# A change to a kernel

A Trainium2 kernel in Tile for eight cores. Each change is traced through the code before it is run; then its result is given, and at the end why.

## The inputs

From the reference program:

~~~python
D_MODEL = 1024
BATCH = 1
SEQ = 1024
DEPTH = 1
CHUNK = 64
POOL_WINDOWS = (2, 4, 8, 16)
POOL_GROUP = 64
D_POOL = POOL_GROUP * len(POOL_WINDOWS)
N_HEADS = 8
HEAD_DIM = 64
D_ATTN = N_HEADS * HEAD_DIM
N_PREV_CHUNKS = 8
BAND = (N_PREV_CHUNKS + 1) * CHUNK
REL_CLIP = 128
N_REL = 2 * REL_CLIP + 1
D_CONV = 256
CONV_WIDTH = 31
D_FF = 4 * D_MODEL
N_BRANCH = 3
IN_SIZES = (D_POOL, D_ATTN, D_ATTN, D_ATTN, 2 * D_CONV, N_BRANCH * D_MODEL)
IN_SPLITS = tuple(int(v) for v in np.cumsum(IN_SIZES)[:-1])
D_IN = int(sum(IN_SIZES))
ALPHA = (2.0 * DEPTH) ** 0.25
BETA = (8.0 * DEPTH) ** -0.25
LN_EPS = 1e-5
NEG_INF = -1e30
kernel_name = "hybrid_chunk_causal_pool_attn_conv_block"
_drawn_inputs = setup_float32
def setup_float32(seed: int = 0) -> dict:
    key = jax.random.key(0)
    ks = jax.random.split(key, 26)
    L, D = DEPTH, D_MODEL
    def nrm(k, shape, scale):
        return jax.random.normal(k, shape, jnp.float32) * scale
    return {
        'x': nrm(ks[0], (BATCH, SEQ, D), 1.0),
        'c': nrm(ks[1], (BATCH, D), 1.0),
        'w_ada': nrm(ks[2], (L, D, 6 * D), 0.5 * D ** -0.5),
        'b_ada': nrm(ks[3], (L, 6 * D), 0.02),
        'w_in': nrm(ks[4], (L, D, D_IN), D ** -0.5),
        'b_gate': nrm(ks[5], (L, N_BRANCH * D), 0.1),
        'w_pool': nrm(ks[6], (L, len(POOL_WINDOWS), POOL_GROUP, POOL_GROUP), POOL_GROUP ** -0.5),
        'pool_scale': 1.0 + nrm(ks[7], (L, D_POOL), 0.1),
        'rel_bias': nrm(ks[8], (L, N_HEADS, N_REL), 0.1),
        'conv_w': nrm(ks[9], (L, CONV_WIDTH, D_CONV), CONV_WIDTH ** -0.5),
        'conv_b': nrm(ks[10], (L, D_CONV), 0.02),
        'conv_ln_g': 1.0 + nrm(ks[11], (L, D_CONV), 0.05),
        'conv_ln_b': nrm(ks[12], (L, D_CONV), 0.02),
        'w_br_pool': nrm(ks[13], (L, D_POOL, D), BETA * D_POOL ** -0.5),
        'w_br_attn': nrm(ks[14], (L, D_ATTN, D), BETA * D_ATTN ** -0.5),
        'w_br_conv': nrm(ks[15], (L, D_CONV, D), BETA * D_CONV ** -0.5),
        'w_o': nrm(ks[16], (L, D, D), BETA * D ** -0.5),
        'ln_mix_g': 1.0 + nrm(ks[17], (L, D), 0.05),
        'ln_mix_b': nrm(ks[18], (L, D), 0.02),
        'w_ff1': nrm(ks[19], (L, D, D_FF), D ** -0.5),
        'b_ff1': nrm(ks[20], (L, D_FF), 0.02),
        'w_ff2': nrm(ks[21], (L, D_FF, D), BETA * D_FF ** -0.5),
        'b_ff2': nrm(ks[22], (L, D), 0.02),
        'ln_ff_g': 1.0 + nrm(ks[23], (L, D), 0.05),
        'ln_ff_b': nrm(ks[24], (L, D), 0.02),
    }
def setup_float32(seed=0):
    import zlib
    import numpy as np
    out = dict(_drawn_inputs(seed))
    spreads = {}
    factors = {'b_ada': 3.627,
     'b_gate': 8.0,
     'pool_scale': 8.0,
     'rel_bias': 31.624,
     'conv_b': 8.0,
     'conv_ln_g': 34.385,
     'conv_ln_b': 64.0,
     'w_br_attn': 3.407,
     'ln_mix_b': 2.924,
     'b_ff1': 8.0,
     'b_ff2': 8.0,
     'ln_ff_b': 2.849}
    for name, (base, spread) in spreads.items():
        noise = np.random.default_rng([zlib.crc32(name.encode()), seed]).standard_normal(out[name].shape)
        drawn = base * np.exp(spread * noise) if base else spread * noise
        out[name] = __import__('jax').numpy.asarray(drawn.astype(out[name].dtype))
    for name, factor in factors.items():
        out[name] = (out[name] * factor).astype(out[name].dtype)
    return out
def setup_inputs():
    return {k: jnp.asarray(v).astype(jnp.bfloat16) for k, v in setup_float32(0).items()}
~~~

## The kernel

This version passes the check below.

~~~python
from contextlib import ExitStack
import numpy as np
import concourse.bass as bass
from concourse import mybir
BF = mybir.dt.bfloat16
F32 = mybir.dt.float32
I32 = mybir.dt.int32
ALU = mybir.AluOpType
ACT = mybir.ActivationFunctionType
ALPHA = 2.0 ** 0.25
EPS = 1e-5
C8 = ("core_a", "core_b", "hbm")
KB = 1024
RSQ = (1.93119314, -1.36475455, 0.43356914)
def input_shard_spec():
    return {
        "c": (None, C8),
        "w_ada": (None, C8, None),
        "rel_bias": (None, C8, None),
        "w_br_pool": (None, None, C8),
        "w_br_attn": (None, None, C8),
        "w_br_conv": (None, None, C8),
    }
def kernel(tc, ins, outs):
    nc = tc.nc
    import ml_dtypes
    bf = ml_dtypes.bfloat16
    G = [list(range(8))]
    def sync_after(inst, dep):
        tc.add_manual_dep(inst.ins, dep.ins.name, mybir.DependencyInfo(mybir.DependencyClass.Sync, mybir.DependencyReason.DATA), reason="order of loads")
    cnt = np.zeros((8, 128, 2, 16), np.float32)
    for r in range(8):
        for tl in range(2):
            for p in range(128):
                w = (2, 4, 8, 16)[tl * 2 + p // 64]
                for t in range(16):
                    cnt[r, p, tl, t] = 1.0 / (min(t + 1, w) if r == 0 else w)
    msk = np.ones((8, 128, 1), np.float32)
    msk[0] = 0.0
    cnt = np.concatenate([cnt.reshape(8, 128, 32), msk], axis=2)
    idf = np.concatenate([np.eye(128), np.eye(128)[::-1]], axis=1).astype(bf)
    ident_d = nc.inline_tensor(idf, name="c_ident")
    cnt_d = nc.inline_tensor(cnt, name="c_cnt")
    w_in = ins["w_in"]
    with (
        tc.sbuf_pool(name="map", bufs=1) as mp,
        tc.sbuf_pool(name="sm", bufs=1) as sm,
        tc.sbuf_pool(name="wk", bufs=2) as wk,
        tc.psum_pool(name="ps2", bufs=2) as ps2,
        tc.psum_pool(name="ps1", bufs=4) as ps1,
        ExitStack() as es,
    ):
        def M(name, shape, off, dt=BF):
            return mp.tile(shape, dt, name=name, offset=int(off * KB))
        def pb2(shape, dt=F32):
            return ps2.tile(shape, dt, name="b2", tag="b2")
        def pb1(shape, dt=F32):
            return ps1.tile(shape, dt, name="b1", tag="b1")
        wf1 = [None] * 8
        wf2 = [None] * 8
        wada = M("wada", [128, 6144], 56)
        wcp = M("wcp", [128, 8, 768], 68)
        UTr = [M(f"UTr{i}", [128, 8, 4, 128], 80 + 8 * i) for i in range(2)]
        dgs = M("dgs", [128, 2, 31, 128], 96)
        qT = M("qT", [128, 1024], 112)
        kT = M("kT", [128, 1024], 114)
        V = M("V", [128, 8, 128], 116)
        B = M("B", [128, 640], 118, F32)
        snegs = [M(f"sneg{i}", [128, 640], 120.5 + 2.5 * i, F32) for i in range(2)]
        Ps = [M(f"P{i}", [128, 640], 125.5 + 1.25 * i) for i in range(2)]
        UTm = M("UTm", [128, 8, 1024], 128)
        wg = M("wg", [128, 8, 3, 128], 144)
        gt = [[M(f"gt{b}{n}", [128, 512], 150 + b + 3 * n) for n in range(2)] for b in range(3)]
        ms = [M(f"m{b}", [128, 512], 156 + b) for b in range(3)]
        x_sb = M("x_sb", [128, 1024], 128)
        xn = M("xn", [128, 1024], 130)
        xo = sm.tile([128, 1024], BF, name="xo")
        uTr = M("uTr", [128, 8, 128], 156)
        wqk = M("wqk", [128, 8, 128], 150)
        wv = M("wv", [128, 8, 64], 152)
        uw = M("uw", [128, 8, 160], 153)
        h2 = M("h2", [128, 2, 160], 176)
        sg = M("sg", [128, 2, 160], 176.625, F32)
        xp = M("xp", [128, 2, 160], 177.875, F32)
        s2 = M("s2", [128, 2, 160], 179.125, F32)
        s4 = M("s4", [128, 2, 160], 180.375, F32)
        s8 = M("s8", [128, 160], 181.625, F32)
        s16 = M("s16", [128, 160], 182.25, F32)
        pt = M("pt", [128, 2, 128], 182.875, F32)
        pp = M("pp", [128, 2, 128], 183.875)
        hc = M("hc", [128, 2, 128], 184.375)
        cn = M("cn", [128, 256], 184.875)
        st_ = M("st_", [128, 2, 128], 185.375, F32)
        sy = M("sy", [128, 2, 128], 186.375, F32)
        PCm = M("PCm", [128, 4, 128], 187.375)
        PTs = [M(f"PT{i}", [128, 640], 86 + 1.25 * i) for i in range(2)]
        wo = M("wo", [128, 8, 1024], 40)
        MAPEND = 188.375
        es.enter_context(tc.manual_schedule())
        pid = nc.sync.partition_id()
        pidp = nc.gpsimd.partition_id()
        c_sb = sm.tile([128, 1], BF, name="c_sb")
        nc.scalar.dma_start(out=c_sb[:], in_=ins["c"][0, :].rearrange("(p o) -> p o", o=1))
        idt = sm.tile([128, 256], BF, name="idt")
        nc.scalar.dma_start(out=idt[:], in_=ident_d[:, :])
        ident = idt[:, 0:128]
        flip = idt[:, 128:256]
        nc.sync.dma_start(out=x_sb[:], in_=ins["x"][0, bass.ds(pid * 128, 128), :])
        cw_sb = sm.tile([31, 256], BF, name="cw_sb")
        nc.scalar.dma_start(out=cw_sb[:], in_=ins["conv_w"][0, :, :])
        nc.scalar.dma_start(out=wada[:, 0:2048], in_=ins["w_ada"][0, :, 0:2048])
        rows1 = sm.tile([48, 128], BF, name="rows1")
        nc.scalar.dma_start(out=rows1[:], in_=ins["b_ada"][0, :].rearrange("(r p) -> r p", p=128))
        h = pid * 64
        for dst, off in ((wqk[:, :, 0:64], 256), (wqk[:, :, 64:128], 768), (wv[:], 1280)):
            nc.sync.dma_start(out=dst, in_=w_in[0, :, bass.ds(h + off, 64)].rearrange("(k p) c -> p k c", p=128))
        rb = ins["rel_bias"]
        ext = nc.dram_tensor("relext", [1, 512], BF)
        HK = sm.tile([128, 4, 128], BF, name="HK")
        tcol = sm.tile([128, 1], BF, name="tcol")
        def hank(t, off, sp, n=128):
            v = t[0:1, off:off + 1]
            return bass.AP(v.tensor, v.offset, [[sp, 128], [1, n]])
        rb2 = rb[0, :, :]
        nc.gpsimd.dma_start(out=ext[0:1, 0:257], in_=rb2)
        nc.gpsimd.dma_start(out=ext[0:1, 257:512].rearrange("o (j e) -> o j e", e=1), in_=bass.AP(rb2.tensor, rb2[0:1, 256:257].offset, [[257, 1], [0, 255], [1, 1]]))
        nc.gpsimd.dma_start(out=HK[:, 0, :], in_=hank(rb2, 1, 1))
        nc.gpsimd.dma_start(out=tcol[:], in_=hank(rb2, 256, 0, 1))
        mhalf = sm.tile([128, 1], F32, name="mhalf")
        nc.vector.memset(mhalf[:], -0.5)
        onesd = sm.tile([128, 128], BF, name="onesd")
        nc.vector.memset(onesd[:], 1.0 / 1024.0)
        nc.vector.memset(qT[64:128, :], 0.0)
        nc.vector.memset(kT[64:128, :], 0.0)
        nc.vector.memset(V[:, :, 64:128], 1.0)
        wpl = sm.tile([128, 2, 128], BF, name="wpl")
        nc.vector.memset(wpl[:], 0.0)
        cntt = sm.tile([128, 33], F32, name="cntt")
        nc.sync.dma_start(out=cntt[:], in_=cnt_d[bass.ds(pid, 1), :, :].rearrange("o p f -> (o p) f"))
        rows2 = sm.tile([8, 128], BF, name="rows2")
        for n, k in enumerate(("conv_b", "conv_ln_g", "conv_ln_b", "pool_scale")):
            nc.sync.dma_start(out=rows2[2 * n:2 * n + 2, :], in_=ins[k][0, :].rearrange("(t p) -> t p", p=128))
        for g in range(4):
            q = g % 2
            nc.sync.dma_start(out=wpl[64 * q:64 * q + 64, g // 2, 64 * q:64 * q + 64], in_=ins["w_pool"][0, g, :, :])
        rows3 = sm.tile([3, 128], BF, name="rows3")
        nc.sync.dma_start(out=rows3[:], in_=ins["b_gate"][0, :].rearrange("(b r p) -> r b p", b=3, p=128)[bass.ds(pid, 1), :, :].rearrange("o b p -> (o b) p"))
        MODR1 = sm.tile([128, 8, 16], F32, name="MODR1")
        MODR2 = sm.tile([128, 8, 32], F32, name="MODR2")
        PC = M("PC", [128, 8, 4, 128], 160)
        OT = [M(f"OT{i}", [128, 4, 512], 168 + 4 * i) for i in range(2)]
        MT = [sm.tile([128, 8, 64], BF, name=f"MT{i}") for i in range(2)]
        shared = [MODR1[:], MODR2[:], UTr[0][:], UTr[1][:], PC[:], OT[0][:], OT[1][:], MT[0][:], MT[1][:]]
        E_ = {}
        with tc.collective(replica_groups=G, shared_outs=shared, sems=9) as cc:
            sems = list(cc.sems)
            def send(dst, src, pat, sizes=None, a2a=False):
                s = sems.pop()
                kw = {"rearrange": pat} if a2a else {"repeat": pat}
                inc = cc.remote_dma_broadcast_einops(dst, src, remote_sem=s, sizes=sizes, **kw)
                cc.wait_inc(s, inc, acquire=[dst])
            def ln_stats(src, n):
                st = wk.tile([128, 2, 6], F32, name="st", tag="st")
                mv = wk.tile([128, 2], F32, name="mv", tag="mv")
                k = (n + 511) // 512
                for i in range(k):
                    nc.vector.bn_stats(st[:, i, :], src[:, i * 512:min(n, (i + 1) * 512)])
                nc.vector.bn_aggr(mv[:], st[:, 0:k, :].rearrange("p a b -> p (a b)"))
                rs = wk.tile([128, 1], F32, name="rs", tag="rs")
                nc.vector.tensor_scalar(rs[:], mv[:, 1:2], EPS, None, ALU.add)
                nc.gpsimd.tensor_tensor(rs[:], rs[:], mhalf[:, 0:1], ALU.pow)
                return mv, rs
            ct = sm.tile([128, 1], F32, name="ct")
            nc.scalar.activation(ct[:], c_sb[:], ACT.Tanh, scale=0.5)
            mv, rs = ln_stats(x_sb, 1024)
            nc.gpsimd.dma_start(out=HK[:, 1, :], in_=hank(ext, 129, 1))
            ca = sm.tile([128, 1], BF, name="ca")
            nc.vector.scalar_tensor_tensor(ca[:], ct[:], 1.0, c_sb[:], ALU.add, ALU.mult)
            for i in range(2):
                nc.vector.tensor_scalar(xn[:, i * 512:(i + 1) * 512], x_sb[:, i * 512:(i + 1) * 512], mv[:, 0:1], rs[:], ALU.subtract, ALU.mult)
            cwp = pb1([128, 2, 32], BF)
            for t in range(2):
                nc.tensor.transpose(cwp[:, t, 0:31], cw_sb[:, t * 128:(t + 1) * 128], ident[0:31, 0:31])
            mp1 = pb1([128, 16])
            for j in range(16):
                nc.tensor.matmul(mp1[:, j:j + 1], wada[:, j * 128:(j + 1) * 128], ca[:], start=True, stop=True)
            mod1 = sm.tile([128, 16], F32, name="mod1")
            nc.scalar.activation(mod1[:], mp1[:], ACT.Copy)
            send(MODR1[:], mod1[:], "R p f -> S p R f")
            def warm(n):
                w = pb2([128, 256])
                for _ in range(n):
                    nc.tensor.matmul(w[:], ident, idt[:], start=True, stop=True)
            tps = []
            for hf in range(2):
                tp = pb1([128, 4, 128], BF)
                tps.append(tp)
                for k in range(4):
                    nc.tensor.transpose(tp[:, k, :], xn[:, (4 * hf + k) * 128:(4 * hf + k + 1) * 128], ident)
            nc.vector.tensor_copy(uTr[:, 0:4, :], tps[0][:])
            lastev = nc.scalar.activation(uTr[:, 4:8, :], tps[1][:], ACT.Copy)
            send(UTr[0][:], uTr[:, 0:4, :], "R p k t -> S p R k t")
            send(UTr[1][:], uTr[:, 4:8, :], "R p k t -> S p R k t")
            rp = pb1([128, 48], BF)
            nc.tensor.transpose(rp[:], rows1[:], ident[0:48, 0:48])
            cw = sm.tile([128, 2, 31], BF, name="cw")
            cwf = sm.tile([128, 11], F32, name="cwf")
            nc.vector.tensor_scalar(cw[:], cwp[:, :, 0:31], 0.5, None, ALU.mult)
            nc.vector.tensor_scalar(cwf[:], cwp[:, 0, 20:31], 0.5, None, ALU.mult)
            nc.gpsimd.tensor_tensor(
                dgs[:, 1, :, :], ident.rearrange("p (o d) -> p o d", o=1).broadcast_to([128, 31, 128]),
                cw[:, 1, :].rearrange("p (j o) -> p j o", o=1).broadcast_to([128, 31, 128]), ALU.mult)
            for i in (2, 3):
                nc.vector.tensor_copy(HK[:, i, :], tcol[:].to_broadcast([128, 128]))
            nc.vector.memset(HK[0:64, 0, 0:64], -1e30)
            nc.vector.memset(HK[64:128, 3, 64:128], -1e30)
            badc = sm.tile([128, 48], F32, name="badc")
            nc.vector.tensor_copy(badc[:], rp[:])
            warm(6)
            bp = pb2([128, 1024])
            for kt, i in enumerate((3, 2, 2, 1, 0)):
                nc.tensor.matmul(bp[:, kt * 128:kt * 128 + 128], HK[:, i, :], flip, start=True, stop=True)
            nc.scalar.activation(B[:], bp[:, 0:640], ACT.Copy)
            warm(14)
            nc.vector.tensor_tensor(
                dgs[:, 0, 0:20, :], ident.rearrange("p (o d) -> p o d", o=1).broadcast_to([128, 20, 128]),
                cw[:, 0, 0:20].rearrange("p (j o) -> p j o", o=1).broadcast_to([128, 20, 128]), ALU.mult)
            for j in range(20, 31):
                nc.scalar.activation(dgs[:, 0, j, :], ident, ACT.Copy, scale=cwf[:, j - 20:j - 19])
            ld0 = nc.sync.dma_start(out=wcp[:, :, 256:768], in_=w_in[0, :, 1792:2304].rearrange("(k p) c -> p k c", p=128))
            sync_after(ld0, lastev)
            nc.sync.dma_start(out=wcp[:, :, 0:256], in_=w_in[0, :, 0:256].rearrange("(k p) c -> p k c", p=128))
            for b in range(3):
                nc.sync.dma_start(
                    out=wg[:, :, b, :],
                    in_=w_in[0, :, bass.ds(pid * 128 + 2304 + 1024 * b, 128)].rearrange("(k p) c -> p k c", p=128))
            nc.sync.dma_start(out=wada[:, 2048:6144], in_=ins["w_ada"][0, :, 2048:6144])
            for hf in range(2):
                nc.sync.dma_start(out=xo[64 * hf:64 * hf + 64, :], in_=ins["x"][0, bass.ds(pid * 64 + 512 * hf, 64), :])
            wbr = M("wbr", [128, 8, 128], 88.5)
            nc.sync.dma_start(out=wbr[:, 0:2, :], in_=ins["w_br_pool"][0, :, :].rearrange("(k p) c -> p k c", p=128))
            nc.sync.dma_start(out=wbr[:, 2:6, :], in_=ins["w_br_attn"][0, :, :].rearrange("(p a) c -> p a c", p=128))
            nc.sync.dma_start(out=wbr[:, 6:8, :], in_=ins["w_br_conv"][0, :, :].rearrange("(k p) c -> p k c", p=128))
            rows4 = sm.tile([72, 128], BF, name="rows4")
            for n, k in enumerate(("ln_mix_g", "ln_mix_b", "b_ff2", "ln_ff_g", "ln_ff_b")):
                nc.sync.dma_start(out=rows4[8 * n:8 * n + 8, :], in_=ins[k][0, :].rearrange("(t p) -> t p", p=128))
            nc.sync.dma_start(out=rows4[40:72, :], in_=ins["b_ff1"][0, :].rearrange("(f p) -> f p", p=128))
            bulk = []
            def bload(out, in_, depth=3):
                ld = nc.sync.dma_start(out=out, in_=in_)
                if len(bulk) >= depth:
                    sync_after(ld, bulk[-depth])
                bulk.append(ld)
                return ld
            for k in range(0, 8, 1):
                bload(out=wo[:, k:k + 1, :], in_=ins["w_o"][0, k * 128:(k + 1) * 128, :].rearrange("(k p) c -> p k c", p=128))
            MOD = sm.tile([128, 48], F32, name="MOD")
            def modred(src, n0, n1):
                nc.vector.tensor_reduce(MOD[:, n0:n1], src.rearrange("p r f -> p f r"), mybir.AxisListType.X, ALU.add)
                nc.vector.scalar_tensor_tensor(MOD[:, n0:n1], MOD[:, n0:n1], 0.5, badc[:, n0:n1], ALU.mult, ALU.add)
            modred(MODR1[:], 0, 16)
            SC1 = sm.tile([128, 8], F32, name="SC1")
            nc.vector.tensor_scalar(SC1[:], MOD[:, 8:16], 1.0, None, ALU.add)
            qk = pb2([128, 2, 512])
            vp = pb1([128, 8, 64])
            for k in range(8):
                nc.vector.tensor_scalar(
                    UTm[:, k, :].rearrange("p (r t) -> p r t", r=8), UTr[k // 4][:, :, k % 4, :],
                    SC1[:, k:k + 1], MOD[:, k:k + 1], ALU.mult, ALU.add)
                for n in range(2):
                    nc.tensor.matmul(qk[:, n, :], wqk[:, k, :], UTm[:, k, n * 512:(n + 1) * 512], start=k == 0, stop=k == 7)
                for i in range(8):
                    nc.tensor.matmul(vp[:, i, :], UTm[:, k, i * 128:(i + 1) * 128], wv[:, k, :], start=k == 0 and i == 0, stop=k == 7 and i == 7)
            for k in range(8):
                nc.scalar.activation(uw[:, k, 32:160], uTr[:, k, :], ACT.Identity, scale=SC1[:, k:k + 1], bias=MOD[:, k:k + 1])
            prev = (pidp + 7) % 8
            nc.gpsimd.tensor_copy(uw[:, :, 0:32], UTm[:].rearrange("p k (r t) -> p r k t", r=8)[:, bass.ds(prev, 1), :, 96:128].rearrange("p o k t -> p (o k) t"))
            for n in range(2):
                if n == 0:
                    nc.vector.tensor_scalar(qT[0:64, 0:512], qk[0:64, 0, :], 0.125, None, ALU.mult)
                    nc.vector.tensor_copy(kT[0:64, 0:512], qk[64:128, 0, :])
                else:
                    nc.scalar.activation(qT[0:64, 512:1024], qk[0:64, 1, :], ACT.Copy, scale=0.125)
                    nc.scalar.activation(kT[0:64, 512:1024], qk[64:128, 1, :], ACT.Copy)
            nc.vector.tensor_copy(V[:, :, 0:64], vp[:])
            es.close()
            es.enter_context(tc.manual_schedule(engines={mybir.EngineType.PE, mybir.EngineType.Pool, mybir.EngineType.SP}))
            oT = [M(f"oT{i}", [64, 512], 90.5 + i) for i in range(2)]
            at = [dict() for _ in range(8)]
            def geo(i):
                j0 = max(0, i - 4)
                return j0, i - j0 + 1
            def aS(i):
                j0, nk = geo(i)
                nn = nk * 128
                S = pb2([128, 1024])
                for a in range(0, nn, 512):
                    w = min(512, nn - a)
                    nc.tensor.matmul(S[:, a:a + w], qT[:, i * 128:i * 128 + 128], kT[:, j0 * 128 + a:j0 * 128 + a + w], start=True, stop=True)
                nmx = wk.tile([128, 1], F32, name="nmx", tag="nmx")
                sneg = snegs[i % 2]
                sme = wk.tile([128, 1], F32, name="sme", tag="sme")
                nc.vector.tensor_tensor_reduce(
                    out=sneg[:, :nn], in0=S[:, :nn], in1=B[:, 640 - nn:640], scale=-1.0, scalar=3.0e38,
                    op0=ALU.add, op1=ALU.min, accum_out=nmx[:])
                nc.scalar.activation(Ps[i % 2][:, :nn], sneg[:, :nn], ACT.Exp, bias=nmx[:], scale=-1.0, accum_out=sme[:])
                at[i]["sme"] = sme
            def aT(i):
                j0, nk = geo(i)
                nn = nk * 128
                P = Ps[i % 2]
                ri = wk.tile([128, 1], F32, name="ri", tag="ri")
                nc.vector.reciprocal(ri[:], at[i]["sme"][:])
                nc.vector.tensor_scalar(P[:, :nn], P[:, :nn], ri[:], None, ALU.mult)
                PTp = pb1([128, 640], BF)
                for t in range(nk):
                    nc.tensor.transpose(PTp[:, t * 128:t * 128 + 128], P[:, t * 128:t * 128 + 128], ident)
                PT = PTs[i % 2]
                at[i]["PT"] = PT
                if i % 2:
                    nc.vector.tensor_copy(PT[:, :nn], PTp[:, :nn])
                else:
                    nc.scalar.activation(PT[:, :nn], PTp[:, :nn], ACT.Copy)
            def aV(i):
                j0, nk = geo(i)
                PT = at[i]["PT"]
                op = pb1([128, 128])
                for t in range(nk):
                    nc.tensor.matmul(op[:], V[:, j0 + t, :], PT[:, t * 128:t * 128 + 128], start=t == 0, stop=t == nk - 1)
                nc.vector.tensor_copy(oT[i // 4][:, (i % 4) * 128:(i % 4) * 128 + 128], op[0:64, :])
            def sendOT(i):
                send(OT[i][:], oT[i][:], "R (b a) t -> S (R b) a t", sizes=dict(a=4))
            zp = {}
            def z(f):
                if not zp:
                    zp["t"] = pb2([128, 2, 512])
                zt = zp["t"][:, f // 3, (f % 3) * 160:(f % 3) * 160 + 160]
                for k in range(8):
                    nc.tensor.matmul(zt, wcp[:, k, f * 128:(f + 1) * 128], uw[:, k, :], start=k == 0, stop=k == 7)
                return zt
            cvf = sm.tile([128, 4, 2], F32, name="cvf")
            cvh = sm.tile([128, 4, 2], F32, name="cvh")
            bgh = sm.tile([128, 3], F32, name="bgh")
            def cols2():
                p = pb1([128, 16], BF)
                nc.tensor.transpose(p[:, 0:8], rows2[:], ident[0:8, 0:8])
                nc.tensor.transpose(p[:, 8:11], rows3[:], ident[0:3, 0:3])
                nc.vector.tensor_copy(cvf[:], p[:, 0:8].rearrange("p (a b) -> p a b", a=4))
                nc.vector.tensor_scalar(cvh[:], p[:, 0:8].rearrange("p (a b) -> p a b", a=4), 0.5, None, ALU.mult)
                nc.vector.tensor_scalar(bgh[:], p[:, 8:11], 0.5, None, ALU.mult)
            def poolmix():
                gp, dv = nc.gpsimd, nc.vector
                dv.tensor_scalar(xp[:, :, 0:32], xp[:, :, 0:32], cntt[:, 32:33], None, ALU.mult)
                dv.tensor_tensor(s2[:, :, 1:160], xp[:, :, 1:160], xp[:, :, 0:159], ALU.add)
                dv.tensor_tensor(s4[:, :, 3:160], s2[:, :, 3:160], s2[:, :, 1:158], ALU.add)
                gp.tensor_tensor(s8[:, 7:160], s4[:, 1, 7:160], s4[:, 1, 3:156], ALU.add)
                gp.tensor_tensor(s16[64:128, 15:160], s8[64:128, 15:160], s8[64:128, 7:152], ALU.add)
                for p0, t, s, w in ((0, 0, s2[:, 0, :], 2), (64, 0, s4[:, 0, :], 4), (0, 1, s8[:], 8), (64, 1, s16[:], 16)):
                    sl = slice(p0, p0 + 64)
                    gp.tensor_scalar(pt[sl, t, 16:128], s[sl, 48:160], 1.0 / w, None, ALU.mult)
                    gp.tensor_tensor(pt[sl, t, 0:16], s[sl, 32:48], cntt[sl, t * 16:t * 16 + 16], ALU.mult)
                gp.tensor_tensor(pp[:], pt[:], xp[:, :, 32:160], ALU.subtract)
            def poolout():
                with tc.high_priority():
                    po = pb1([128, 2, 128])
                    for t in range(2):
                        nc.tensor.matmul(po[:, t, :], wpl[:, t, :], pp[:, t, :], start=True, stop=True)
                    for t in range(2):
                        nc.vector.tensor_scalar(PCm[:, t, :], po[:, t, :], cvf[:, 3, t:t + 1], None, ALU.mult)
            cvp = {}
            def glu():
                for t in range(2):
                    nc.scalar.activation(sg[:, t, :], zp[4 + t], ACT.Tanh, scale=0.5)
                for t in range(2):
                    nc.vector.scalar_tensor_tensor(h2[:, t, :], sg[:, t, :], 1.0, zp[2 + t], ALU.add, ALU.mult)
                nc.vector.tensor_scalar(h2[:, :, 0:32], h2[:, :, 0:32], cntt[:, 32:33], None, ALU.mult)
            def conv(t, j0, j1):
                if not cvp:
                    cvp["p"] = pb1([128, 2, 128])
                cp = cvp["p"]
                for j in range(j0, j1):
                    nc.tensor.matmul(cp[:, t, :], dgs[:, t, j, :], h2[:, t, 2 + j:130 + j], start=j == 0, stop=j == 30)
                if j1 == 31:
                    nc.vector.tensor_scalar(hc[:, t, :], cp[:, t, :], cvf[:, 0, t:t + 1], None, ALU.add)
            def convln1():
                with tc.high_priority():
                    tp = pb1([128, 256], BF)
                    for t in range(2):
                        nc.tensor.transpose(tp[:, t * 128:(t + 1) * 128], hc[:, t, :], ident)
                    mv, rs = ln_stats(tp[:], 256)
                    nc.vector.tensor_scalar(cn[:], tp[:], mv[:, 0:1], rs[:], ALU.subtract, ALU.mult)
            def convln2():
                with tc.high_priority():
                    tq = pb1([128, 2, 128], BF)
                    for t in range(2):
                        nc.tensor.transpose(tq[:, t, :], cn[:, t * 128:(t + 1) * 128], ident)
                    for t in range(2):
                        nc.scalar.activation(st_[:, t, :], tq[:, t, :], ACT.Tanh, scale=cvh[:, 1, t:t + 1], bias=cvh[:, 2, t:t + 1])
                        nc.vector.tensor_scalar(sy[:, t, :], tq[:, t, :], cvh[:, 1, t:t + 1], cvh[:, 2, t:t + 1], ALU.mult, ALU.add)
                    nc.vector.scalar_tensor_tensor(PCm[:, 2:4, :], st_[:], 1.0, sy[:], ALU.add, ALU.mult)
            def sendPC():
                send(PC[:], PCm[:], "R p f t -> S p R f t")
            gps = {}
            def gate_a(b, n):
                gps[b, n] = pb1([128, 512])
                for k in range(4):
                    nc.tensor.matmul(gps[b, n][:], wg[:, k, b, :], UTm[:, k, n * 512:(n + 1) * 512], start=k == 0, stop=False)
            def gate_b(b, n):
                for k in range(4, 8):
                    nc.tensor.matmul(gps[b, n][:], wg[:, k, b, :], UTm[:, k, n * 512:(n + 1) * 512], start=False, stop=k == 7)
            def gate_e(b, n):
                nc.scalar.activation(gt[b][n][:], gps[b, n][:], ACT.Tanh, bias=bgh[:, b:b + 1], scale=0.5)
            def gate(b, n):
                gate_a(b, n)
                gate_b(b, n)
                gate_e(b, n)
            def branch(n):
                with tc.high_priority():
                    for b, fts in ((0, (0, 1)), (2, (6, 7)), (1, (2, 3, 4, 5))):
                        ps = pb1([128, 512])
                        for ft in fts:
                            if b == 0:
                                rhs = PC[:, 4 * n:4 * n + 4, ft, :]
                            elif b == 2:
                                rhs = PC[:, 4 * n:4 * n + 4, ft - 4, :]
                            else:
                                rhs = OT[n][:, ft - 2, :]
                            nc.tensor.matmul(ps[:], wbr[:, ft, :], rhs, start=ft == fts[0], stop=ft == fts[-1])
                        nc.vector.scalar_tensor_tensor(ms[b][:], gt[b][n][:], 1.0, ps[:], ALU.add, ALU.mult)
                        if b == 2:
                            nc.vector.tensor_tensor(ms[0][:], ms[0][:], ms[2][:], ALU.add)
                    mT = M(f"mT{n}", [128, 8, 64], 84 + n)
                    nc.vector.tensor_tensor(mT[:].rearrange("p s t -> p (s t)"), ms[0][:], ms[1][:], ALU.add)
                    send(MT[n][:], mT[:], "R p S t -> S p R t", a2a=True)
            def ada2():
                p = pb1([128, 32])
                for j in range(32):
                    nc.tensor.matmul(p[:, j:j + 1], wada[:, 2048 + j * 128:2048 + (j + 1) * 128], ca[:], start=True, stop=True)
                mod2 = sm.tile([128, 32], F32, name="mod2")
                nc.vector.tensor_copy(mod2[:], p[:])
                send(MODR2[:], mod2[:], "R p f -> S p R f")
            GM = sm.tile([128, 8], F32, name="GM")
            SC2 = sm.tile([128, 8], F32, name="SC2")
            BG = sm.tile([128, 8], F32, name="BG")
            rc4 = sm.tile([128, 72], F32, name="rc4")
            axT = M("axT", [128, 8, 128], 80, F32)
            def cols4():
                with tc.high_priority():
                    p = pb1([128, 72], BF)
                    nc.tensor.transpose(p[:], rows4[:], ident[0:72, 0:72])
                    nc.vector.tensor_copy(rc4[:], p[:])
                    modred(MODR2[:], 16, 48)
                    nc.vector.tensor_scalar(GM[:], MOD[:, 16:24], 0.5, None, ALU.mult)
                    nc.vector.tensor_scalar(SC2[:], MOD[:, 32:40], 1.0, None, ALU.add)
                    nc.vector.tensor_tensor(BG[:], rc4[:, 16:24], MOD[:, 40:48], ALU.mult)
                    expand()
            XP = {n: sm.tile([128, 8, 64], BF, name="xp_" + n) for n in ("H2", "GF", "BF", "G5")}
            for i, n in enumerate(("G1", "B1", "S2")):
                XP[n] = M("xp_" + n, [128, 8, 64], 92.5 + i)
            def expand():
                for n, src in (("G1", rc4[:, 0:8]), ("B1", rc4[:, 8:16]), ("S2", SC2[:]), ("H2", MOD[:, 24:32]), ("GF", rc4[:, 24:32]), ("BF", rc4[:, 32:40]), ("G5", MOD[:, 40:48])):
                    nc.gpsimd.tensor_copy(XP[n][:], src.rearrange("p (d o) -> p d o", o=1).broadcast_to([128, 8, 64]))
            def xoT():
                p = pb1([128, 8, 128], BF)
                for k in range(8):
                    nc.tensor.transpose(p[:, k, :], xo[:, k * 128:(k + 1) * 128], ident)
                nc.scalar.activation(axT[:], p[:], ACT.Copy, scale=ALPHA)
            for f in (2, 4, 3, 5):
                zp[f] = z(f)
            glu()
            aS(0)
            cols2()
            zp[0] = z(0)
            zp[1] = z(1)
            for t in range(2):
                nc.scalar.activation(xp[:, t, :], zp[t], ACT.Copy)
            poolmix()
            aS(1)
            conv(0, 0, 31)
            aT(0)
            aS(2)
            conv(1, 0, 16)
            aV(0)
            aT(1)
            conv(1, 16, 31)
            convln1()
            aS(3)
            aT(2)
            aV(1)
            gate_a(0, 0)
            aS(4)
            aV(2)
            convln2()
            poolout()
            sendPC()
            aT(3)
            gate_b(0, 0)
            gate_e(0, 0)
            aS(5)
            aV(3)
            sendOT(0)
            aT(4)
            ada2()
            aS(6)
            gate_a(2, 0)
            aV(4)
            aT(5)
            aS(7)
            gate_b(2, 0)
            gate_e(2, 0)
            aV(5)
            aT(6)
            gate_a(1, 0)
            aV(6)
            aT(7)
            gate_b(1, 0)
            gate_e(1, 0)
            aV(7)
            sendOT(1)
            branch(0)
            xoT()
            cols4()
            gate_a(0, 1)
            gate_b(0, 1)
            gate_e(0, 1)
            for i in range(8):
                wf1[i] = M(f"wf1_{i}", [128, 8, 512], 8 * i if i < 5 else 56 + 8 * (i - 5))
                for kh in range(4):
                    bload(out=wf1[i][:, 2 * kh:2 * kh + 2, :], in_=ins["w_ff1"][0, 256 * kh:256 * kh + 256, i * 512:(i + 1) * 512].rearrange("(k p) c -> p k c", p=128))
            w2o = [96, 104, 112, 120, 144, 152, 80, 88]
            hb = [dict() for _ in range(2)]
            def lnsub(stp, xh, src, gx):
                with tc.high_priority():
                    mb = wk.tile([128, 64], BF, name="mb", tag="mb")
                    sq = wk.tile([128, 64], F32, name="sq", tag="sq")
                    v = wk.tile([128, 64], F32, name="v64", tag="v64")
                    y0 = wk.tile([128, 64], I32, name="y0", tag="y0")
                    y1 = wk.tile([128, 64], F32, name="y1", tag="y1")
                    rs = wk.tile([128, 64], BF, name="rs64", tag="rs64")
                    yf = y0[:].bitcast(F32)
                    nc.vector.tensor_copy(y1[:], stp[:, 0:64])
                    nc.vector.tensor_copy(mb[:], stp[:, 0:64])
                    nc.vector.tensor_tensor(sq[:], y1[:], y1[:], ALU.mult)
                    nc.vector.tensor_tensor(xh[:], src, bc(mb), ALU.subtract)
                    nc.vector.scalar_tensor_tensor(v[:], stp[:, 64:128], EPS, sq[:], ALU.add, ALU.subtract)
                    nc.vector.tensor_tensor(xh[:], xh[:], gx[:], ALU.mult)
                    nc.vector.tensor_scalar(y0[:], v[:].bitcast(I32), -0.5, 1597063007.0, ALU.mult, ALU.add)
                    nc.vector.tensor_tensor(sq[:], yf, yf, ALU.mult)
                    nc.vector.tensor_tensor(sq[:], sq[:], v[:], ALU.mult)
                    nc.vector.tensor_scalar(y1[:], yf, RSQ[2], None, ALU.mult)
                    nc.vector.scalar_tensor_tensor(sq[:], sq[:], RSQ[1] / RSQ[2], sq[:], ALU.add, ALU.mult)
                    nc.vector.scalar_tensor_tensor(rs[:], sq[:], RSQ[0] / RSQ[2], y1[:], ALU.add, ALU.mult)
                    nc.vector.tensor_tensor(xh[:], xh[:], bc(rs), ALU.mult)
            def bc(t):
                return t[:].rearrange("p (o t) -> p o t", o=1).broadcast_to([128, 8, 64])
            def stat_mm(src):
                stp = pb1([128, 128])
                for d in range(8):
                    nc.tensor.matmul(stp[:], onesd[:], src[:, d, :, :].rearrange("p a t -> p (a t)"), start=d == 0, stop=d == 7)
                return stp
            def mk(n, nm, shape, off, dt=BF):
                return M(f"{nm}{n}", shape, (176 if n == 0 else 168) + off, dt)
            def chain(n):
                b = hb[n]
                b["rq"] = mk(n, "rq", [128, 8, 2, 64], 0)
                b["xq"] = mk(n, "xq", [128, 8, 2, 64], 2)
                b["q"] = mk(n, "q", [128, 8, 64], 4, F32)
                b["xh"] = mk(n, "xh", [128, 8, 64], 6)
                b["u2"] = mk(n, "u2", [128, 8, 64], 7)
                rq, xq, q, xh, u2 = b["rq"], b["xq"], b["q"], b["xh"], b["u2"]
                pss = [pb1([128, 4, 64]) for _ in range(2)]
                for d in range(8):
                    ps = pss[d % 2]
                    for k in range(8):
                        nc.tensor.matmul(ps[:, d // 2, :], wo[:, k, d * 128:(d + 1) * 128], MT[n][:, k, :], start=k == 0, stop=k == 7)
                    with tc.high_priority():
                        nc.vector.scalar_tensor_tensor(rq[:, d, 0, :], ps[:, d // 2, :], GM[:, d:d + 1], axT[:, d, n * 64:n * 64 + 64], ALU.mult, ALU.add)
                        nc.scalar.activation(rq[:, d, 1, :], rq[:, d, 0, :], ACT.Square)
                yield
                stp = stat_mm(rq)
                lnsub(stp, xh, rq[:, :, 0, :], XP["G1"])
                with tc.high_priority():
                    nc.vector.tensor_tensor(xq[:, :, 0, :], xh[:], XP["B1"][:], ALU.add)
                    nc.vector.tensor_tensor(xq[:, :, 1, :], xq[:, :, 0, :], xq[:, :, 0, :], ALU.mult)
                yield
                stp = stat_mm(xq)
                lnsub(stp, xh, xq[:, :, 0, :], XP["S2"])
                with tc.high_priority():
                    nc.vector.tensor_tensor(u2[:], xh[:], XP["H2"][:], ALU.add)
                for d in range(8):
                    nc.scalar.activation(q[:, d, :], xq[:, d, 0, :], ACT.Identity, scale=ALPHA, bias=BG[:, d:d + 1])
                yield
            hT = [M(f"hT{n}", [128, 32, 64], 160 + 4 * n) for n in range(2)]
            ffts = [M(f"fft{i}", [128, 8, 64], 184.375 + 2 * i, F32) for i in range(2)]
            fps = {}
            def ff1(n, g, parts=(0, 1)):
                if 0 in parts:
                    fps[n, g] = pb1([128, 8, 64])
                ps = fps[n, g]
                u2 = hb[n]["u2"]
                for hf in parts:
                    for f in range(4 * hf, 4 * hf + 4):
                        for k in range(8):
                            nc.tensor.matmul(ps[:, f, :], wf1[2 * g + f // 4][:, k, (f % 4) * 128:(f % 4 + 1) * 128], u2[:, k, :], start=k == 0, stop=k == 7)
                if 1 not in parts:
                    return
                t = ffts[(g + n) % 2]
                b1 = rc4[:, 40 + 8 * g:48 + 8 * g]
                hs = hT[n][:, 8 * g:8 * g + 8, :]
                if (g + n) % 2:
                    for f in range(8):
                        nc.scalar.activation(t[:, f, :], ps[:, f, :], ACT.Relu, bias=b1[:, f:f + 1])
                    nc.gpsimd.tensor_tensor(hs, t[:], t[:], ALU.mult)
                else:
                    nc.vector.tensor_tensor(t[:], ps[:], b1.rearrange("p (f o) -> p f o", o=1).broadcast_to([128, 8, 64]), ALU.add)
                    nc.vector.scalar_tensor_tensor(hs, t[:], 0.0, t[:], ALU.max, ALU.mult)
            accs = [pb2([128, 2, 512]) for _ in range(2)]
            acc = [a[:, :, 0:256].rearrange("p e (d t) -> p e d t", d=4) for a in accs]
            def ff2(n, c):
                for d in range(8):
                    for f in range(4):
                        nc.tensor.matmul(acc[n][:, d % 2, d // 2, :], wf2[c][:, f, d * 128:(d + 1) * 128], hT[n][:, 4 * c + f, :], start=c == 0 and f == 0 and d < 2, stop=c == 7 and f == 3 and d >= 6)
            c0 = chain(0)
            next(c0)
            gate_a(1, 1)
            next(c0)
            gate_b(1, 1)
            gate_e(1, 1)
            gate(2, 1)
            next(c0)
            branch(1)
            for i in range(8):
                wf2[i] = M(f"wf2_{i}", [128, 4, 1024], w2o[i])
                for kh in range(4):
                    bload(out=wf2[i][:, kh:kh + 1, :], in_=ins["w_ff2"][0, i * 512 + kh * 128:i * 512 + kh * 128 + 128, :].rearrange("(k p) c -> p k c", p=128), depth=4)
            ff1(0, 0)
            c1 = chain(1)
            next(c1)
            ff1(0, 1, (0,))
            next(c1)
            ff1(0, 1, (1,))
            ff1(0, 2)
            ff1(0, 3, (0,))
            next(c1)
            ff1(0, 3, (1,))
            ff2(0, 0)
            ff2(0, 1)
            for g in range(4):
                ff1(1, g)
            for c in range(2, 8):
                ff2(0, c)
        OUTA = [M(f"OUTA{i}", [64, 8, 1024], 128 if i == 0 else 56) for i in range(2)]
        with tc.collective(replica_groups=G, shared_outs=[OUTA[0][:], OUTA[1][:]], sems=2) as cc:
            sems = list(cc.sems)
            def final(n):
                b = hb[n]
                rq, q, xh = b["rq"], b["q"], b["xh"]
                for e in range(2):
                    nc.vector.tensor_tensor(rq[:, e::2, 0, :], acc[n][:, e, :, :], XP["G5"][:, e::2, :], ALU.mult)
                    nc.vector.tensor_tensor(rq[:, e::2, 0, :], rq[:, e::2, 0, :], q[:, e::2, :], ALU.add)
                    nc.scalar.activation(rq[:, e::2, 1, :], rq[:, e::2, 0, :], ACT.Square)
                yield
                stp = stat_mm(rq)
                lnsub(stp, xh, rq[:, :, 0, :], XP["GF"])
                yT = mk(n, "yT", [128, 8, 64], 7)
                nc.vector.tensor_tensor(yT[:], xh[:], XP["BF"][:], ALU.add)
                yield
                tp = pb1([64, 8, 128], BF)
                for d in range(8):
                    nc.tensor.transpose(tp[:, d, :], yT[:, d, :], ident)
                y = mk(n, "y", [64, 1024], 2)
                nc.vector.tensor_copy(y[:, 0:512], tp[:, 0:4, :].rearrange("p d t -> p (d t)"))
                nc.scalar.activation(y[:, 512:1024], tp[:, 4:8, :].rearrange("p d t -> p (d t)"), ACT.Copy)
                inc = cc.remote_dma_broadcast_einops(OUTA[n][:], y[:], remote_sem=sems[n], repeat="R p f -> S p R f")
                cc.wait_inc(sems[n], inc, acquire=[OUTA[n][:]])
                nc.sync.dma_start(out=outs[0][0, n * 512:(n + 1) * 512, :].rearrange("(r p) f -> p r f", p=64), in_=OUTA[n][:])
                yield
            f0 = final(0)
            next(f0)
            ff2(1, 0)
            ff2(1, 1)
            next(f0)
            for c in range(2, 6):
                ff2(1, c)
            next(f0)
            ff2(1, 6)
            ff2(1, 7)
            f1 = final(1)
            next(f1)
            next(f1)
            next(f1)
~~~

## The check

Each version is built for the chip and then run in the instruction-level simulator with its race detector on. The run must end, and the outputs must be finite and agree with the reference within bounds. A version can fail by a data race, a semaphore race, a deadlock, NaN or inf, wrong values, a read of memory that it has not written, or a refusal by the build. The simulator fills memory that was never written with NaN and refuses most reads of bytes that still belong to an earlier tile. Tile gives a tile its slot at its first write; tiles of one tag take their slots in the order in which the code first writes them, while other ready work may be reordered; a deadlock over slots is found when the kernel is built.

## Change 1, to the kernel above

~~~diff
--- before.py
+++ after.py
@@ -2,6 +2,8 @@
 import numpy as np
 import concourse.bass as bass
 from concourse import mybir
+from concourse.kernels.custom_comms.operand import DstId, remote_transfer
+from concourse.libnrt import PhysicalAddress, get_dma_mask_from_physical, logical_to_physical_core_id
 BF = mybir.dt.bfloat16
 F32 = mybir.dt.float32
 I32 = mybir.dt.int32
@@ -415,7 +417,7 @@
                 gate_b(b, n)
                 gate_e(b, n)
             def branch(n):
-                with tc.high_priority():
+                with (tc.high_priority() if n == 0 else ExitStack()):
                     for b, fts in ((0, (0, 1)), (2, (6, 7)), (1, (2, 3, 4, 5))):
                         ps = pb1([128, 512])
                         for ft in fts:
@@ -454,11 +456,11 @@
                     nc.vector.tensor_scalar(SC2[:], MOD[:, 32:40], 1.0, None, ALU.add)
                     nc.vector.tensor_tensor(BG[:], rc4[:, 16:24], MOD[:, 40:48], ALU.mult)
                     expand()
-            XP = {n: sm.tile([128, 8, 64], BF, name="xp_" + n) for n in ("H2", "GF", "BF", "G5")}
+            XP = {n: sm.tile([128, 8, 64], BF, name="xp_" + n) for n in ("H2", "G5")}
             for i, n in enumerate(("G1", "B1", "S2")):
                 XP[n] = M("xp_" + n, [128, 8, 64], 92.5 + i)
             def expand():
-                for n, src in (("G1", rc4[:, 0:8]), ("B1", rc4[:, 8:16]), ("S2", SC2[:]), ("H2", MOD[:, 24:32]), ("GF", rc4[:, 24:32]), ("BF", rc4[:, 32:40]), ("G5", MOD[:, 40:48])):
+                for n, src in (("G1", rc4[:, 0:8]), ("B1", rc4[:, 8:16]), ("S2", SC2[:]), ("H2", MOD[:, 24:32]), ("G5", MOD[:, 40:48])):
                     nc.gpsimd.tensor_copy(XP[n][:], src.rearrange("p (d o) -> p d o", o=1).broadcast_to([128, 8, 64]))
             def xoT():
                 p = pb1([128, 8, 128], BF)
@@ -650,30 +652,63 @@
             for c in range(2, 8):
                 ff2(0, c)
         OUTA = [M(f"OUTA{i}", [64, 8, 1024], 128 if i == 0 else 56) for i in range(2)]
-        with tc.collective(replica_groups=G, shared_outs=[OUTA[0][:], OUTA[1][:]], sems=2) as cc:
+        GBr = [M(f"gbr{i}", [64, 1024], 40 + 2 * i) for i in range(2)]
+        for t, k in zip(GBr, ("ln_ff_g", "ln_ff_b")):
+            nc.sync.dma_start(out=t[:], in_=ins[k][0:1, :].broadcast_to([64, 1024]))
+        with tc.collective(replica_groups=G, shared_outs=[OUTA[0][:], OUTA[1][:]], sems=4) as cc:
             sems = list(cc.sems)
+            def to_rank0(dst, src, sem, out):
+                for arm in tc.SwitchCoreId([mybir.EngineType.Pool, mybir.EngineType.SP], n=512):
+                    rk = arm.logical % 8
+                    ph = logical_to_physical_core_id(arm.logical - rk, arm.node_id_4 & 1, trn_type="TRN2")
+                    free = get_dma_mask_from_physical(int(arm) % 128, ph)
+                    es_ = [e for e in range(16) if free >> e & 1]
+                    es_ = (es_[4:8] + es_[12:16]) if len(es_) == 16 else es_[:8]
+                    mask = sum(1 << e for e in es_)
+                    to = DstId(rid=arm.pa.rid, pnc=PhysicalAddress.from_phys(ph).pnc)
+                    cc.remote_dma_fused([remote_transfer(dst_ids=[to], dma_engine_mask=mask, remote_sem=sem.sem, src=src, dst=dst[:, rk, :])])
+                    if rk == 0:
+                        cc.wait_inc(sem, 64, acquire=[dst])
+                        nc.sync.dma_start(out=out, in_=dst)
             def final(n):
                 b = hb[n]
-                rq, q, xh = b["rq"], b["q"], b["xh"]
+                rq, q = b["rq"], b["q"]
                 for e in range(2):
                     nc.vector.tensor_tensor(rq[:, e::2, 0, :], acc[n][:, e, :, :], XP["G5"][:, e::2, :], ALU.mult)
                     nc.vector.tensor_tensor(rq[:, e::2, 0, :], rq[:, e::2, 0, :], q[:, e::2, :], ALU.add)
                     nc.scalar.activation(rq[:, e::2, 1, :], rq[:, e::2, 0, :], ACT.Square)
                 yield
-                stp = stat_mm(rq)
-                lnsub(stp, xh, rq[:, :, 0, :], XP["GF"])
-                yT = mk(n, "yT", [128, 8, 64], 7)
-                nc.vector.tensor_tensor(yT[:], xh[:], XP["BF"][:], ALU.add)
+                sp = pb1([64, 2])
+                for d in range(8):
+                    for e in range(2):
+                        nc.tensor.matmul(sp[:, e:e + 1], rq[:, d, e, :], onesd[:, 0:1], start=d == 0 and e == 0, stop=d == 7 and e == 1)
+                tp = [pb1([64, 4, 128], BF) for _ in range(2)]
+                for d in range(8):
+                    nc.tensor.transpose(tp[d // 4][:, d % 4, :], rq[:, d, 0, :], ident)
+                def col(nm, dt=F32, w=1):
+                    return wk.tile([64, w], dt, name=nm, tag=nm)
+                mv, nv, v, y0, y1, rs, nm = col("fmv", F32, 2), col("fnv"), col("fv"), col("fy0", I32), col("fy1"), col("frs"), col("fnm")
+                yf = y0[:].bitcast(F32)
+                with tc.high_priority():
+                    nc.vector.tensor_copy(mv[:], sp[:])
+                    nc.vector.scalar_tensor_tensor(nv[:], mv[:, 0:1], mv[:, 0:1], mv[:, 1:2], ALU.mult, ALU.subtract)
+                    nc.vector.tensor_scalar(v[:], nv[:], -1.0, EPS, ALU.mult, ALU.add)
+                    nc.vector.tensor_scalar(y0[:], v[:].bitcast(I32), -0.5, 1597063007.0, ALU.mult, ALU.add)
+                    nc.vector.tensor_tensor(nv[:], yf, yf, ALU.mult)
+                    nc.vector.tensor_scalar(y1[:], yf, RSQ[2], None, ALU.mult)
+                    nc.vector.tensor_tensor(nv[:], nv[:], v[:], ALU.mult)
+                    nc.vector.scalar_tensor_tensor(nv[:], nv[:], RSQ[1] / RSQ[2], nv[:], ALU.add, ALU.mult)
+                    nc.vector.scalar_tensor_tensor(rs[:], nv[:], RSQ[0] / RSQ[2], y1[:], ALU.add, ALU.mult)
+                    nc.vector.scalar_tensor_tensor(nm[:], mv[:, 0:1], -1.0, rs[:], ALU.mult, ALU.mult)
                 yield
-                tp = pb1([64, 8, 128], BF)
-                for d in range(8):
-                    nc.tensor.transpose(tp[:, d, :], yT[:, d, :], ident)
                 y = mk(n, "y", [64, 1024], 2)
-                nc.vector.tensor_copy(y[:, 0:512], tp[:, 0:4, :].rearrange("p d t -> p (d t)"))
-                nc.scalar.activation(y[:, 512:1024], tp[:, 4:8, :].rearrange("p d t -> p (d t)"), ACT.Copy)
-                inc = cc.remote_dma_broadcast_einops(OUTA[n][:], y[:], remote_sem=sems[n], repeat="R p f -> S p R f")
-                cc.wait_inc(sems[n], inc, acquire=[OUTA[n][:]])
-                nc.sync.dma_start(out=outs[0][0, n * 512:(n + 1) * 512, :].rearrange("(r p) f -> p r f", p=64), in_=OUTA[n][:])
+                nc.vector.tensor_scalar(y[:, 0:512], tp[0][:].rearrange("p d t -> p (d t)"), mv[:, 0:1], rs[:], ALU.subtract, ALU.mult)
+                nc.scalar.activation(y[:, 512:1024], tp[1][:].rearrange("p d t -> p (d t)"), ACT.Identity, scale=rs[:], bias=nm[:])
+                for e in range(2):
+                    sl = slice(512 * e, 512 * e + 512)
+                    nc.vector.tensor_tensor(y[:, sl], y[:, sl], GBr[0][:, sl], ALU.mult)
+                    nc.vector.tensor_tensor(y[:, sl], y[:, sl], GBr[1][:, sl], ALU.add)
+                    to_rank0(OUTA[n][:, :, sl], y[:, sl], sems[2 * n + e], outs[0][0, n * 512:(n + 1) * 512, sl].rearrange("(r p) f -> p r f", p=64))
                 yield
             f0 = final(0)
             next(f0)
~~~

### Trace

**Step 1, the hunks.**
- Imports: `DstId`, `remote_transfer`, `PhysicalAddress` and two mask and id helpers.
- `branch(n)`: high priority only for n == 0. It touches pb1 tiles, `ms`, `mT1` and the `MT[1]` send.
- `XP` and `expand`: "GF" and "BF" go, so `sm` loses two [128, 8, 64] bf16 tiles.
- Tail: new `GBr` at map 40 and 42 KiB with two SP loads; semaphores go from 2 to 4; new `to_rank0`; `final` rewritten (`sp`, two `tp`, seven `wk` tags, `y`, two half-width sends each).

**Step 2, `branch(1)`.** Could the priority change let a slot be written too early, or block one? PE, Pool and SP follow code order under `manual_schedule(engines={PE, Pool, SP})`. The three `ps = pb1([128, 512])` are first written by PE in that order. Their VectorE readers may be placed later, but nothing they need comes after them: `gt[b][1]`, `PC` and `OT[1]` are all produced earlier. `ms[0]`, `ms[1]` and `ms[2]` are single tiles already read by branch(0), and Tile tracks that write-after-read. Only the timing moves.

**Step 3, removed names.** Does anything still read `XP["GF"]` or `XP["BF"]`? The readers were `lnsub(stp, xh, ..., XP["GF"])` and `XP["BF"][:]` in `final`, both deleted. `G5` stays in the dictionary and in `expand`. `chain` uses G1, B1, S2 and H2, all kept. The new `final` no longer unpacks `xh` and does not use it.

**Step 4, space.** `sm` gives back 2 × 1024 bytes per partition. The new `wk` tags are fmv (8 bytes) and six of 4 bytes, two buffers each; at 32 bytes a slot that is 448. The total falls.

**Step 5, `GBr` placement.** [64, 1024] bf16 is 2 KiB, so the tiles cover 40–42 and 42–44. That lies inside `wo` (40–56). `wf1[4]` ends at 40, `wf1[5]` starts at 56, and `OUTA[1]` covers 56–72. Who still reads `wo`? chain(1)'s matmuls, traced earlier; Tile makes the load wait for them. Could SP then block PE? SP has issued all `wf1` and `wf2` loads by then, and its later work is the output store, which PE does not need. No cycle. The source `broadcast_to([64, 1024])` repeats rows only on the source side, and the destination names each element once.

**Step 6, the statistics.** `sp` is [64, 2]. Each matmul has stationary `rq[:, d, e, :]` ([128, 64]) and moving `onesd[:, 0:1]` ([128, 1]), giving [64, 1]. Two groups share one bank, so do the flags hold?
- d=0, e=0 has start, which clears the bits of the bank over partitions 0–63, writes column 0 and sets its bit.
- d=0, e=1 has no start; the bit of column 1 is clear, so it overwrites.
- d=1, e=0 adds; a middle trip such as d=4, e=1 adds; d=7, e=1 carries stop.

This is the idiom in the Trainium skill's PSUM page: one `first_mm` in the bank and disjoint columns. With onesd = 1/1024, column 0 is the mean and column 1 the mean square.

**Step 7, transposes and slots.** `rq[:, d, 0, :]` [128, 64] goes to `tp[d // 4][:, d % 4, :]` [64, 128], bf16 to bf16, unit step and even runs. Each `tp` tile has its own bank, so the bits a transpose clears do not touch `sp`. Slots: f0 holds three of the four pb1 slots across `ff2(1, 2..5)`, which writes only `acc`. In f1 `sp` takes the fourth; the two `tp` reuse slots whose readers (the copy to `mv`, then the y writes) were traced in f0. Those readers wait for nothing from f1. No slot cycle appears.

**Step 8, the column arithmetic.** nv = m·m − E2 = −var; v = −nv + EPS. y0 is the integer seed, with the same constants as `lnsub`. Then t = y²·v; (t + R1/R2)·t; (that + R0/R2)·(y·R2), which is y(R0 + R1t + R2t²). nm = −m·rs. VectorE computes (tp − m)·rs and ScalarE rs·tp + nm, so the halves agree. Pointer scalars are fp32 [64, 1], and each VectorE operation has at most one PSUM tensor. `y1` is read after `y0` is written, and `nv` is reused in place at equal addresses.

**Step 9, gain and shift.** Feature order in `y` is d·128 + p, matching `(t p)` of the old `rows4`. `GBr` holds the raw row on 64 partitions, and `y` also starts at partition 0. `y` for n=0 is at 178–180 and for n=1 at 170–172: the old `xq` bytes, last read inside `chain`. `rq` (176–178) and `q` (180–182) are not covered. Every `y` half is written in full before it is multiplied.

**Step 10, the transfer.** Each rank sends `y[:, sl]` [64, 512] to `dst[:, rk, :]` of rank 0, also [64, 512]. Semaphore index 2n+e gives 0, 1, 2, 3: one per transfer. The mask has 8 engines: with 16 free, positions 4–7 and 12–15; otherwise the first eight. At one increment per engine, 8 ranks × 8 engines = 64, which is `wait_inc(sem, 64, ...)`. Can 64 be reached with a sender missing? Not with 8 each; all are needed. A mask with fewer than 8 free engines would hang, but the helper's body is left out. The increment of `remote_dma_fused` is also not printed.

**Step 11, waits and order.** Rank 0's SP waits for the other ranks' Pool sends. Those sends need only local `y`, and no rank waits on rank 0. So rank 0's SP stall cannot close a cycle. The e=0 store reads columns 0–511 while remote writes land in 512–1023: disjoint bytes. The remote writes into rank 0's `OUTA` follow the entry of the collective with `shared_outs`, whose list is unchanged.

**Step 12, the output.** `if rk == 0:` encloses the store, so ranks 1 to 7 never write `outs[0]`. On rank 0 the four stores cover rows 0–511 and 512–1023 by both column halves: complete. Whether the check reads other ranks' outputs is not shown; if it did, unwritten bytes would be NaN.

**Step 13, weighing.** No printed line yields a wrong value, an unordered access or a slot cycle. The riskiest new access is rank 0's read of `OUTA`, closed by `cc.wait_inc(sem, 64, acquire=[dst])` with 8 × 8 increments. The residual risks are the rank-0-only output and the unseen rules of the switch and fused-DMA builder. A pass is the likelier forecast.

Verdict before the run: it passes the check (chance of passing: 70 in 100).

### Result

The version passed the check.

## Why change 1 passed

A near version read memory that it had not written, or went out of bounds:

~~~text
concourse.bass_interp.WorkerFailure: Worker process crashed during simulation: 8 (exit code 1)
Worker 8 raised RuntimeError: Attempt to read data for sbuf tensor OUTA0_2188 (id: 185) accessed memory that's potentially conflicting with
- UTm_122 (line 56, id: 19)
~~~

From that version to this one:

~~~diff
--- before.py
+++ after.py
@@ -658,6 +658,6 @@
         with tc.collective(replica_groups=G, shared_outs=[OUTA[0][:], OUTA[1][:]], sems=4) as cc:
             sems = list(cc.sems)
-            def to_rank0(dst, src, sem):
-                for arm in tc.SwitchCoreId([mybir.EngineType.Pool], n=512):
+            def to_rank0(dst, src, sem, out):
+                for arm in tc.SwitchCoreId([mybir.EngineType.Pool, mybir.EngineType.SP], n=512):
                     rk = arm.logical % 8
                     ph = logical_to_physical_core_id(arm.logical - rk, arm.node_id_4 & 1, trn_type="TRN2")
@@ -670,4 +670,5 @@
                     if rk == 0:
                         cc.wait_inc(sem, 64, acquire=[dst])
+                        nc.sync.dma_start(out=out, in_=dst)
             def final(n):
                 b = hb[n]
@@ -708,6 +709,5 @@
                     nc.vector.tensor_tensor(y[:, sl], y[:, sl], GBr[0][:, sl], ALU.mult)
                     nc.vector.tensor_tensor(y[:, sl], y[:, sl], GBr[1][:, sl], ALU.add)
-                    to_rank0(OUTA[n][:, :, sl], y[:, sl], sems[2 * n + e])
-                    nc.sync.dma_start(out=outs[0][0, n * 512:(n + 1) * 512, sl].rearrange("(r p) f -> p r f", p=64), in_=OUTA[n][:, :, sl])
+                    to_rank0(OUTA[n][:, :, sl], y[:, sl], sems[2 * n + e], outs[0][0, n * 512:(n + 1) * 512, sl].rearrange("(r p) f -> p r f", p=64))
                 yield
             f0 = final(0)
~~~

The place where this change could most easily have broken is the read of `OUTA`. Only the core with `rk == 0` receives anything: `to` is built from `ph`, the core of `arm.logical - rk`, so the seven other ranks send and their own `OUTA` is never written. `OUTA[0]` sits at 128 KiB, on the 16 KiB where `UTm` was.

The near version ended `to_rank0` at the `wait_inc` and put `nc.sync.dma_start(... in_=OUTA[n][:, :, sl])` after the join, so every rank ran it. There the bytes still belonged to `UTm`, which is what the message says: a read of `OUTA0` against `UTm_122`. That the failing worker is a rank other than 0 is likely. The join does not help: it can wait for a count, but puts no data into a peer's buffer.

This version moves the store under `if rk == 0:` and adds `mybir.EngineType.SP` to the switch, since SP issues it. On rank 0 `cc.wait_inc(sem, 64, acquire=[dst])` runs nothing itself, but the store, a later read of `dst`, waits for the 64. Each of the four transfers has its own semaphore, `sems[2 * n + e]`.

The deciding rule, that a read of bytes still belonging to an earlier tile is refused, comes from the check and the message.

On a chip. No chip run of this version is shown, and a pass in the simulator leaves that open.

The trace in hindsight. The forecast was right. Step 12 decided it, quoting `if rk == 0:` around the store, but it weighed only unwritten outputs on the other ranks. It missed that those ranks' `OUTA` is unwritten, so that keeping them from reading it is the main protection; step 13 credits only the `wait_inc`.

Step 7 is false in "f0 holds three of the four pb1 slots across `ff2(1, 2..5)`": the only reader of `sp`, the copy to `mv`, is traced before those calls, so two tiles, the `tp` pair, still have readers to come.

Step 10 rested on a guess, one increment per engine, and on left-out helper bodies. The pass settles in the simulator that 64 is reached and that output written by rank 0 alone is accepted.

Step 11 is too strong in "no rank waits on rank 0": by its own last sentence the remote writes follow the collective's entry, so the senders need rank 0's `OUTA` to be ready first. That readiness comes before rank 0's stores, so its conclusion that no cycle closes still stands.

To carry over. When an all-core broadcast becomes a send to one rank and nothing else writes the receive buffer, check that every read of it is confined to that rank's arm, because on the other ranks the buffer is never written.
